# A change to a kernel

A Trainium2 kernel in Tile. Each change is traced through the code before it is run; then its result is given, and at the end why.

## The inputs

From the reference program:

~~~python
D_MODEL = 2048
BATCH = 1
SEQ = 256
DEPTH = 2
GRID_W = 64
CTX_LEN = 256
HEAD_DIM = 128
NA_HEADS = 8
NA_WIDTH = NA_HEADS * HEAD_DIM
NA_KH_MAX = 8
NA_KW = 16
S5_WIDTH = 1024
S5_GROUP = 16
S5_GROUPS = S5_WIDTH // S5_GROUP
S5_STATE = 64
DT_MIN = 1e-3
DT_MAX = 1e-1
GQA_HEADS = 16
GQA_KV_HEADS = 4
GQA_WIDTH = GQA_HEADS * HEAD_DIM
GQA_KV_WIDTH = GQA_KV_HEADS * HEAD_DIM
ROPE_THETA = 10000.0
Q_BLOCK = 128
EVEN_IN = 4 * NA_WIDTH + 2 * S5_WIDTH
EVEN_OUT = NA_WIDTH + S5_WIDTH
ODD_IN = 2 * GQA_WIDTH + 2 * GQA_KV_WIDTH
DN_ALPHA = (2 * DEPTH) ** 0.25
DN_BETA = (8 * DEPTH) ** -0.25
LN_EPS = 1e-6
RMS_EPS = 1e-6
kernel_name = "hybrid_natten_s5_gqa_flow_backbone"
~~~

The reference program's inputs, by name, type and shape:

~~~text
x: float32 [1, 256, 2048]
c: float32 [1, 2048]
ctx: float32 [1, 256, 2048]
c_ctx: float32 [2048]
ada_w: float32 [2, 2048, 6144]
ada_b: float32 [2, 6144]
ln_g: float32 [2, 2048]
ln_b: float32 [2, 2048]
ev_w_in: float32 [1, 2048, 6144]
ev_w_out: float32 [1, 2048, 2048]
na_rpb: float32 [1, 8, 15, 31]
s5_a_re: float32 [1, 2, 64, 64]
s5_a_im: float32 [1, 2, 64, 64]
s5_log_dt: float32 [1, 2, 64]
s5_b_re: float32 [1, 2, 64, 64, 16]
s5_b_im: float32 [1, 2, 64, 64, 16]
s5_c_re: float32 [1, 2, 64, 16, 64]
s5_c_im: float32 [1, 2, 64, 16, 64]
s5_d: float32 [1, 1024]
s5_glu_w: float32 [1, 1024, 1024]
s5_glu_b: float32 [1, 1024]
od_w_in: float32 [1, 2048, 5120]
od_w_out: float32 [1, 2048, 2048]
q_norm_g: float32 [1, 128]
k_norm_g: float32 [1, 128]
~~~

## The kernel

This version passes the check below. Parts that the changes do not touch are left out, as marked.

~~~python
import math
from contextlib import ExitStack
import numpy as np
import concourse.bass as bass
import concourse.tile as tile
from concourse import mybir
from concourse._compat import with_exitstack
from concourse.masks import make_identity
import concourse._compat as _compat
def _warn_once_fixed(msg, *args, **kwargs):
    kwargs.pop("level", None)
    pass
_compat.warn_once_per_call_stack = _warn_once_fixed
_compat.log.warn_once_per_call_stack = _warn_once_fixed
try:
    import concourse.bass as _b
    _b.log.warn_once_per_call_stack = _warn_once_fixed
except Exception:
# ... lines 19 to 25 left out
P = 128
D = 2048
T = 256
NT = 512
KT = D // P
HD = 128
SCALE = HD ** -0.5
ALPHA = 4.0 ** 0.25
EV_IN = 6144
OD_IN = 5120
NAH = 8
G = 64
GH = 32
Q = 8
NC_ = NT // Q
LN_EPS = 1e-6
# ... lines 42 to 51 stand in the diff
    bigp = ctx.enter_context(tc.tile_pool(name="bigp", bufs=1))
    mm = ctx.enter_context(tc.tile_pool(name="mm", bufs=2, space=bass.MemoryType.PSUM))
    bb = ctx.enter_context(tc.tile_pool(name="bb", bufs=6, space=bass.MemoryType.PSUM))
    dr = ctx.enter_context(tc.tile_pool(name="dr", bufs=1, space=bass.MemoryType.DRAM))
    ctx.enter_context(tc.manual_schedule())
    def bank():
        return bb.tile([P, 512], F32, name="b")
    def mbank():
        return mm.tile([P, 512], F32, name="m")
    def act(o, i, f=AF.Copy, **kw):
        return S.activation(o, i, f, **kw)
    ident = const.tile([P, P], F32, name="ident")
    make_identity(nc, ident)
    big_h = bigp.tile([P, KT, NT], F32R, name="big_h")
    big_l = bigp.tile([P, KT, NT], F32R, name="big_l")
    tabs = const.tile([P, 320], F32, name="tabs")
    SY.dma_start(tabs, A["consts"])
# ... lines 69 to 78 left out
    for r0, n, a in ((0, 16, A["c"]), (16, 16, A["c_ctx"]), (32, 16, A["ln_g"]), (48, 16, A["ln_b"]),
                     (64, 8, A["s5_glu_b"]), (72, 1, A["q_norm_g"]), (73, 1, A["k_norm_g"])):
        SY.dma_start(vrow[r0:r0 + n], dram(a, 0, [[P, n], [1, P]]))
    pv = mbank()
    PE.transpose(pv[:, :nrow], vrow, ident[:nrow, :nrow])
    vcol = const.tile([P, nrow], F32, name="vcol")
    V.tensor_copy(vcol, pv[:, :nrow])
    cst = const.tile([P, KT, 32], F32, name="cst")
# ... lines 87 to 99 left out
    mod = [const.tile([P, 2, 2, KT], F32, name=f"mod{l}") for l in range(2)]
    class Stream:
        def __init__(self):
            self.jobs, self.raw, self.tl = [], {}, {}
            self.i = self.nl = self.ns = 0
        def add(self, w, ld, k0, nk, c0, ncol):
            self.jobs.append((w, ld, k0, nk, c0, ncol))
        def load(self):
            w, ld, k0, nk, c0, ncol = self.jobs[self.nl]
            r = wpool.tile([P, 2048], F32, name="wraw")
            SY.dma_start(r[:, :nk * ncol].rearrange("p (k n) -> p k n", k=nk),
                         dram(w, k0 * P * ld + c0, [[ld, P], [P * ld, nk], [1, ncol]]))
            self.raw[self.nl] = r
            self.nl += 1
        def split(self):
            _, _, _, nk, _, ncol = self.jobs[self.ns]
            n = nk * ncol
            r = self.raw.pop(self.ns)
# ... lines 118 to 121 left out
            self.tl[self.ns] = (h[:, :n].rearrange("p (k n) -> p k n", k=nk),
                                l[:, :n].rearrange("p (k n) -> p k n", k=nk))
            self.ns += 1
        def ahead(self, nl):
            while self.nl < min(self.i + nl, len(self.jobs)) and self.nl < self.ns + 2:
                self.load()
        def get(self):
            i = self.i
            self.ahead(2)
            while self.ns < min(i + 2, len(self.jobs)):
                if self.ns >= self.nl:
                    self.load()
                self.split()
                self.ahead(3)
            self.i += 1
            return self.tl.pop(i)
    ws = Stream()
# ... lines 139 to 154 stand in the diff
    def mm3(ps, wh, wl, xh, xl, start, stop):
# ... lines 156 to 162 stand in the diff
        for k in range(nk):
# ... lines 164 to 170 stand in the diff
        for a, ko in enumerate(korder):
            wh, wl = ws.get()
            for t in range(2):
                c = t0 + t * P
                for k in range(8):
                    kk = ko * 8 + k
                    PE.matmul(ps[:, t, :], big_h[:, kk, c:c + P], wh[:, k, :],
                              start=(a == 0 and k == 0 and t == 0), stop=False, skip_group_check=True)
                    PE.matmul(ps[:, t, :], big_h[:, kk, c:c + P], wl[:, k, :],
                              start=False, stop=False, skip_group_check=True)
                    PE.matmul(ps[:, t, :], big_l[:, kk, c:c + P], wh[:, k, :], start=False,
                              stop=(a == 1 and k == 7), skip_group_check=True)
                    if k % 4 == 3:
                        pump()
        return ps
    adw = A["ada_w"]
    adb = A["ada_b"]
    def ada_columns(l, s, ps, row, n, base):
        for q in range(n // P):
            PE.transpose(ps[:, q * P:(q + 1) * P], row[:, q * P:(q + 1) * P], ident)
    def rsqrt(y, v, n, tmp):
        yi = y.bitcast(I32)
        V.tensor_scalar(yi, v.bitcast(I32), 1, None, op0=OP.logical_shift_right)
        V.tensor_scalar(yi, yi, -1.0, float(0x5F3759DF), op0=OP.mult, op1=OP.add)
        for _ in range(4):
            V.tensor_mul(tmp, y, y)
            V.scalar_tensor_tensor(tmp, tmp, -0.5, v, op0=OP.mult, op1=OP.mult)
            V.scalar_tensor_tensor(y, tmp, 1.5, y, op0=OP.add, op1=OP.mult)
    NA_ACC = 6
    UB = 4 * 1024
    for b in range(4):
        ws.add(W_IN, EV_IN, 4 * b, 4, UB, 512)
        ws.add(W_IN, EV_IN, 4 * b, 4, UB + 512, 256)
    for m in range(NA_ACC, 8):
        ws.add(W_IN, EV_IN, 0, KT, UB + m * P, P)
    for m in range(8):
        ws.add(W_IN, EV_IN, 0, KT, 5 * 1024 + m * P, P)
# ... lines 208 to 216 stand in the diff
            for ko in (1, 0):
                ws.add(W_OUT, D, ko * 8, 8, n * 256, 256)
    for half in range(2):
        for n in range(4):
            for ko in (0, 1):
                ws.add(X_IN, OD_IN, ko * 8, 8, 2048 + n * 256, 256)
    for hp in range(8):
        for ko in (0, 1):
            ws.add(X_IN, OD_IN, ko * 8, 8, hp * 256, 256)
        for hh in range(2):
            ws.add(X_IN, OD_IN, 0, KT, 3072 + (2 * hp + hh) * P, P)
    for n in range(8):
        for ko in (0, 1):
            ws.add(X_OUT, D, ko * 8, 8, n * 256, 256)
# ... lines 231 to 236 stand in the diff
        xs, ap_, brow = {}, {}, st.tile([1, 2 * D], F32, name="brow")
        SY.dma_start(brow, dram(adb, 0, [[2 * D, 1], [1, 2 * D]]))
        def load_x(b):
            t = st.tile([P, 4, 512], F32, name="xs")
            for i, a in enumerate((A["ctx"], A["x"])):
                SY.dma_start(t[:, 2 * i:2 * i + 2, :],
                             dram(a, b * 512, [[D, P], [P * D, 2], [1, 512]]))
            xs[b] = t
        def load_ada(b, kq):
            t = st.tile([P, 4, 2, 512], F32, name="adp", bufs=3)
            for s in range(2):
                SY.dma_start(t[:, :, s, :], dram(adw, kq * 4 * P * 3 * D + s * D + b * 512,
                                                 [[3 * D, P], [P * 3 * D, 4], [1, 512]]))
            ap_[b, kq] = t
        apsum = {}
        def ada_piece(b, kq):
            if kq == 0:
                apsum[b] = mbank()
            ps, t = apsum[b], ap_.pop((b, kq))
            for k in range(4):
                for j in range(4):
                    PE.matmul(ps[32 * j:32 * j + 32, :256], cst[:, kq * 4 + k, :],
                              t[:, k, j // 2, (j % 2) * 256:(j % 2) * 256 + 256],
                              start=(kq == 0 and k == 0), stop=False, tile_position=(0, 32 * j))
            if kq == 3:
                for j in range(4):
                    c0 = (j // 2) * D + b * 512 + (j % 2) * 256
                    PE.matmul(ps[32 * j:32 * j + 32, :256], ones, brow[:, c0:c0 + 256],
                              start=False, stop=True, tile_position=(0, 32 * j))
        def ada_done(b):
            ps = apsum.pop(b)
# ... lines 268 to 270 left out
            for q in range(2):
                PE.transpose(pt[:, q * P:(q + 1) * P], row[:, q * P:(q + 1) * P], ident)
# ... lines 273 to 277 left out
        def make_h(b):
            for kk in range(4):
                kt = 4 * b + kk
                ps = mbank()
                for t in range(4):
                    PE.transpose(ps[:, t * P:(t + 1) * P], xs[b][:, t, kk * P:(kk + 1) * P], ident)
                hf = st.tile([P, NT], F32, name="hf", bufs=2)
                for v, o in ((1, 0), (0, T)):
                    act(hf[:, o:o + T], ps[:, o:o + T], AF.Identity, scale=mod[0][:, 1, v, kt:kt + 1],
                        bias=mod[0][:, 0, v, kt:kt + 1])
                V.tensor_copy(big_h[:, kt, :], hf)
                V.tensor_sub(big_l[:, kt, :], hf, big_h[:, kt, :])
        acc = [bank() for _ in range(NA_ACC)]
        def first(b, i, wh, wl):
            ct = i % 4
            for k in range(4):
                kt = 4 * b + k
                mm3(acc[i], wh[:, k, ct * P:(ct + 1) * P], wl[:, k, ct * P:(ct + 1) * P],
                    big_h[:, kt, :], big_l[:, kt, :], kt == 0, kt == KT - 1)
# ... lines 297 to 300 left out
        ws.ahead(2)
        for b in range(4):
# ... lines 303 to 308 left out
            w = ws.get()
            for i in range(NA_ACC):
                if i == 4:
                    w = ws.get()
# ... lines 313 to 321 left out
    gbp = zs.enter_context(tc.tile_pool(name="gbp", bufs=1, side="right", reuse_waits="tile"))
    gb = gbp.tile([P, 8, NT], F32, name="gb")
    uvp = ExitStack()
    uev = uvp.enter_context(tc.tile_pool(name="uev", bufs=2, side="right", reuse_waits="tile"))
    def u_out(m, ps):
        up = uev.tile([P, Q, NC_], F32, name="up")
        act(up, ps.rearrange("p (j i) -> p i j", i=Q))
        GP.dma_start(Ud[m * P:(m + 1) * P, :], up.rearrange("p i j -> p (i j)"))
    for m in range(NA_ACC):
        u_out(m, acc[m])
    for m in range(NA_ACC, 8):
        u_out(m, aform(0, NT))
    uvp.close()
    ev = ph1.enter_context(tc.tile_pool(name="ev", bufs=1, side="right", reuse_waits="tile"))
    def s5_half(hf):
        g0 = hf * GH
        with tc.tile_pool(name=f"sp{hf}", bufs=1, side="right", reuse_waits="tile") as sp:
            yield from s5_body(hf, g0, sp)
    def s5_body(hf, g0, sp):
        sub = ExitStack()
        def subpool(nm):
            sub.close()
            return sub.enter_context(tc.tile_pool(name=f"{nm}{hf}", bufs=1, side="right", reuse_waits="tile"))
        U = sp.tile([P, GH, NC_], F32, name="U")
        St = sp.tile([P, NC_ + 1, 2, GH], F32, name="St")
        pw = sp.tile([P, 10, 2, GH], F32, name="pw")
        l8 = sp.tile([P, 2, GH], F32, name="l8")
        pe_t = sp.tile([P, 10, 2, GH], F32, name="pe_t")
        pd_t = sp.tile([P, 8, 2, GH], F32, name="pd_t")
        bbar = sp.tile([P, 2, GH + 1, 16], F32, name="bbar")
        par = {nm: sp.tile([P, GH, 16], F32, name="p" + nm) for nm in ("s5_c_re", "s5_c_im")}
# ... lines 353 to 379 stand in the diff
            PE.transpose(pa[:, s * GH:(s + 1) * GH], an[:, s].rearrange("g k p -> g (k p)"), ident[:GH, :GH])
        PE.transpose(pa[:16, 64:96], dn, ident[:GH, :GH])
        am = pp.tile([P, 2, GH], F32, name="am")
        act(am.rearrange("p s g -> p (s g)"), pa[:, :64])
        V.memset(dcol, 0.0)
        V.tensor_copy(dcol[:16], pa[:16, 64:96])
        ar, ai = am[:, 0], am[:, 1]
        yield
        def params(nm, isb):
            p = bank()
            t = nat.pop(nm)
            for c in range(16):
                src = t[:, c::16] if isb else t[:, c * P:(c + 1) * P]
                PE.transpose(p[:, c * GH:(c + 1) * GH], src, ident[:GH, :GH])
            o = par[nm] if nm in par else pp.tile([P, GH, 16], F32, name="p" + nm)
            act(o, p.rearrange("p (c g) -> p g c", c=16))
            par[nm] = o
# ... lines 397 to 401 left out
        def tl(nm, k=n):
            if nm not in names:
                names[nm] = pp.tile([P, k], F32, name="d_" + nm)
            return names[nm]
# ... lines 406 to 429 left out
        def vsincos(sn, cn, x, ta, tb, h):
# ... lines 431 to 433 left out
            prev = x
            for i in range(4):
# ... lines 436 to 441 left out
                V.scalar_tensor_tensor(h, ta, -c, prev, op0=OP.mult, op1=OP.add)
                prev = h
# ... lines 444 to 459 left out
        vexp(tl("dt"), ldt, tl("t0"), tl("t1"), tl("t2"))
        yield
        V.tensor_mul(tl("x"), ar, tl("dt"))
        vexp(tl("mag"), tl("x"), tl("t0"), tl("t1"), tl("t2"))
        yield
        V.tensor_mul(tl("x"), ai, tl("dt"))
        vsincos(tl("sn"), tl("cn"), tl("x"), tl("t0"), tl("t1"), tl("t2"))
# ... lines 467 to 471 left out
        den, nr, f = tl("t0"), tl("t1"), pp.tile([P, 2, GH], F32, name="f")
# ... lines 473 to 535 left out
        def drive(bt):
            gs = slice(4 * bt, 4 * bt + 4)
# ... lines 538 to 550 left out
            for g in range(4):
                for s in range(2):
                    o = ps[g // 2].rearrange("p (g s n) -> p g s n", g=2, s=2)[:, g % 2, s]
                    PE.transpose(o, d[:, s, g].rearrange("p c i -> p (c i)"), ident)
            dT = dp.tile([P, 4, 2, P], F32, name="dT", bufs=2)
            for i in range(2):
                act(dT[:, 2 * i:2 * i + 2].rearrange("p g s n -> p (g s n)"), ps[i])
            yield
            pw_ = bank().rearrange("p (g s j) -> p g s j", g=4, s=2)
            for g in range(4):
                for s in range(2):
                    PE.matmul(pw_[:64, g, s], dT[:, g, s, :64], U[:, 4 * bt + g], start=True, stop=True)
                    PE.matmul(pw_[64:, g, s].rearrange("p (b j) -> p b j", b=2), dT[:, g, s, 64:],
# ... lines 564 to 581 stand in the diff
        for j in range(NC_):
            t1 = cp.tile([P, 2, GH], F32, name="sc1", bufs=2)
            t2 = cp.tile([P, 2, GH], F32, name="sc2", bufs=2)
            V.tensor_mul(t1, St[:, j], l8r)
# ... lines 586 to 592 stand in the diff
            tmp = cp.tile([P, 16, 2, GH], F32, name="rtmp")
            act(tmp[64:], sv[:, :16])
            act(sv[:, :16], sv[:, 31:15:-1])
            act(sv[:, 16:], tmp[64:, ::-1])
            yield
        kpl = subpool("s5k")
        V.memset(zk, 0.0)
        V.tensor_copy(zk[:16, 0], ident[:16, :16])
        yout = {}
        def outp(bt):
            gs = slice(4 * bt, 4 * bt + 4)
# ... lines 604 to 621 left out
            for g in range(4):
                PE.matmul(k0[32 * g:32 * g + 32], di[:, g], zk.rearrange("p m c -> p (m c)"),
                          start=True, stop=False, tile_position=(0, 32 * g))
            for s in range(2):
                for g in range(4):
                    c0 = (4 * bt + g) * 16
                    PE.matmul(k0[32 * g:32 * g + 32], bf[:64, s, c0:c0 + 32],
                              e[:64, s, g, 0:8].rearrange("p m c -> p (m c)"),
                              start=False, stop=s == 1, tile_position=(0, 32 * g))
                for g in range(4):
                    c0 = (4 * bt + g) * 16
                    PE.matmul(k1[32 * g:32 * g + 32], bf[64:, s, c0:c0 + 32],
                              e[64:, s, g, 2:10].rearrange("p m c -> p (m c)"),
                              start=s == 0, stop=s == 1, tile_position=(64, 32 * g))
            kp = kpl.tile([P, 240], F32, name="kp", bufs=2)
# ... lines 637 to 649 stand in the diff
                gg = 4 * bt + g
                PE.matmul(py[:, g], tt[:, g], U[:, gg], start=True, stop=False)
                for s in range(2):
                    PE.matmul(py[:, g], e[:, s, g, 1:9].rearrange("p m c -> p (m c)"), St[:, :NC_, s, gg],
# ... lines 654 to 660 stand in the diff
        sub.close()
    def s5_all():
        for hf in range(2):
            yield from s5_half(hf)
    def twosilu(o, ps):
# ... lines 666 to 678 stand in the diff
    with tc.tile_pool(name="glu", bufs=1, side="right", reuse_waits="tile") as gp:
        zf = gp.tile([P, 8, NT], F32, name="zf")
        zh = gp.tile([P, 8, NT], F32R, name="zh")
        zl = gp.tile([P, 8, NT], F32R, name="zl")
# ... lines 683 to 689 stand in the diff
            V.tensor_mul(t, t, yt)
            act(t, t, AF.Tanh, scale=CG)
            act(yt, yt, scale=0.5)
            V.scalar_tensor_tensor(zf[:, m].rearrange("p (j i) -> p i j", i=Q), t, 1.0, yt,
                                   op0=OP.add, op1=OP.mult)
            act(zh[:, m], zf[:, m])
            V.tensor_sub(zl[:, m], zf[:, m], zh[:, m])
        gbh = const.tile([P, 8], F32, name="gbh")
        V.tensor_scalar(gbh, vcol[:, 64:72], 0.5, None, op0=OP.mult)
        for m in range(8):
            ps = aform(0, NT, 8, zh, zl)
            th = gp.tile([P, NT], F32, name="gth", bufs=2)
            act(th, ps, AF.Tanh, scale=0.5, bias=gbh[:, m:m + 1])
            V.scalar_tensor_tensor(gb[:, m], th, 1.0, gb[:, m], op0=OP.add, op1=OP.mult)
            V.tensor_mul(gb[:, m], gb[:, m], zf[:, m])
    ph2 = ExitStack()
    zap = zs.enter_context(tc.tile_pool(name="zap", bufs=1, side="right", reuse_waits="tile"))
    za = zap.tile([P, NAH, NT], F32, name="za")
    ap2 = ph2.enter_context(tc.tile_pool(name="ap2", bufs=2, side="right", reuse_waits="tile"))
    att = ph2.enter_context(tc.tile_pool(name="att", bufs=1, side="right", reuse_waits="tile"))
    def ada_quad(l, s):
        bt = ap2.tile([4, 2, 256], F32, name="abias", bufs=1)
        GP.dma_start(bt, dram(adb, l * 3 * D + s * D, [[256, 4], [1024, 2], [1, 256]]))
        ps = bank()
        for k in range(KT):
            for i in range(2):
                t = ap2.tile([P, 1024], F32, name="aw")
                SY.dma_start(t, dram(adw, (l * D + k * P) * 3 * D + s * D + i * 1024, [[3 * D, P], [1, 1024]]))
                yield
                for j in range(4):
                    PE.matmul(ps[32 * j:32 * j + 32, i * 256:i * 256 + 256], cst[:, k, :], t[:, j * 256:j * 256 + 256],
                              start=(k == 0 and i == 0), stop=False, tile_position=(0, 32 * j), skip_group_check=True)
        for j in range(4):
            PE.matmul(ps[32 * j:32 * j + 32], oh4[:, j], bt.rearrange("j i n -> j (i n)"), start=False, stop=True,
                      tile_position=(0, 32 * j), skip_group_check=True)
# ... lines 725 to 727 left out
        else:
# ... lines 729 to 732 left out
            for q in range(4):
                PE.transpose(pt[:, q * P:(q + 1) * P], row[:, q * P:(q + 1) * P], ident)
            ptv = pt.rearrange("p (i q j v) -> p i q j v", i=2, q=2, j=4)
            for v in range(2):
                for i in range(2):
                    V.tensor_scalar(mod[l][:, s, v, 8 * i:8 * i + 8].rearrange("p (j q) -> p q j", j=4),
                                    ptv[:, i, :, :, v], float(s), None, op0=OP.add)
            yield
    zpad = att.tile([56, P], F32, name="zpad")
    V.memset(zpad, 0.0)
    GP.dma_start(zpad[:, 48:79], dram(A["na_rpb"], 4 * 31, [[15 * 31, NAH], [31, 7], [1, 31]]))
    GP.dma_start(Rd, bass.AP(tensor=zpad.tensor, offset=zpad.offset + 63, ap=[[P, 56], [-1, 64], [1, 64]]))
    def load_bias(h):
# ... lines 746 to 752 stand in the diff
        h = att.tile([P, 512], F32R, name=o + "h", bufs=bufs)
        l = att.tile([P, 512], F32R, name=o + "l", bufs=bufs)
        act(h[:, :n], ps)
        V.tensor_sub(l[:, :n], ps, h[:, :n])
        return h, l
    def softmax_pt(pt, n, name):
        h = att.tile([P, 512], F32R, name=name + "h", bufs=1)
        l = att.tile([P, 512], F32R, name=name + "l", bufs=1)
# ... lines 761 to 771 stand in the diff
        vh, vl = hilo("v", pv_, bufs=1)
        yield
        V.tensor_add(bias.rearrange("p t (k c) -> p t k c", k=4), bias.rearrange("p t (k c) -> p t k c", k=4),
                     negm[:, None, None, :].to_broadcast([P, 2, 4, 64]))
        pl = [bank(), bank()]
        for t in range(2):
            c = T + t * P
            mm3(pl[t], qh[:, c:c + P], ql[:, c:c + P], kh, kl, True, True)
# ... lines 780 to 785 stand in the diff
        mx = att.tile([P, 4], F32, name="mx", bufs=2)
        sm = att.tile([P, 4], F32, name="sm", bufs=2)
        for t in range(2):
            act(pr[:, t, :T], pl[t][:, :T], scale=SCALE)
            V.scalar_tensor_tensor(pr[:, t, T:], pl[t][:, T:], SCALE, bias[:, t], op0=OP.mult, op1=OP.add)
        V.tensor_reduce(mx[:, 0:2], pr, axis=AX.X, op=OP.max)
        V.tensor_reduce(mx[:, 2:4], pc, axis=AX.X, op=OP.max)
        V.tensor_scalar(mx[:, 0:2], mx[:, 0:2], -1.0, None, op0=OP.mult)
        V.tensor_scalar(mx[:, 2:4], mx[:, 2:4], -SCALE, None, op0=OP.mult)
        yield
# ... lines 796 to 806 left out
        for kk in range(2):
            p = bank()
            for k_ in range(2):
                for t in range(2):
                    PE.transpose(p[:, k_ * T + t * P:k_ * T + (t + 1) * P],
                                 pr[:, t, (2 * kk + k_) * P:(2 * kk + k_ + 1) * P], ident)
            pts.append(p)
        p = bank()
        for k_ in range(2):
            for t in range(2):
                PE.transpose(p[:, k_ * T + t * P:k_ * T + (t + 1) * P], pr2[:, t, k_ * P:(k_ + 1) * P], ident)
        pts.append(p)
# ... lines 819 to 825 left out
            s_ = sp_[k_ // 2]
            mm3(po[:, T:], vh[:, k_ * P:(k_ + 1) * P], vl[:, k_ * P:(k_ + 1) * P],
                s_[0][:, k_ % 2], s_[1][:, k_ % 2], k_ == 0, k_ == 3)
        V.tensor_mul(za[:, h], po, gl)
        yield
    def gate_bcast(l, v, dst):
        for j in range(4):
            p = bank()
            PE.matmul(p, sel[32 * j:32 * j + 32, v, :], grow[32 * j:32 * j + 32, l, :], start=True, stop=True,
                      tile_position=(32 * j, 0))
# ... lines 836 to 849 stand in the diff
        c = slice(hf * T, hf * T + T)
        for kt in range(8, 16):
            act(big_h[:, kt, c], gb[:, kt - 8, c], scale=0.25)
            V.scalar_tensor_tensor(big_l[:, kt, c], gb[:, kt - 8, c], 0.25, big_h[:, kt, c], op0=OP.mult, op1=OP.subtract)
        for kt in range(8):
            act(big_h[:, kt, c], za[:, kt, c], scale=0.5)
            V.scalar_tensor_tensor(big_l[:, kt, c], za[:, kt, c], 0.5, big_h[:, kt, c], op0=OP.mult, op1=OP.subtract)
    zs.close()
    ph3 = ExitStack()
    op = ph3.enter_context(tc.tile_pool(name="op", bufs=1, side="right", reuse_waits="tile"))
    gate = op.tile([P, 2, D], F32, name="gate0")
    for v in range(2):
        for _ in gate_bcast(0, v, gate[:, v]):
            pass
    a1 = const.tile([P, 2, KT], F32, name="a1")
    b1 = const.tile([P, 2, KT], F32, name="b1")
# ... lines 866 to 868 left out
        V.tensor_add(b1[:, v], b1[:, v], mod[1][:, 0, v])
    def norm_stats(tt_, st_, mv, n):
        for t in range(2):
            V.bn_aggr(mv[:, t], st_[:, t])
        ve = small.tile([P, 2], F32, name="ve")
        rs = small.tile([P, 2], F32, name="rs")
        tm = small.tile([P, 2], F32, name="tm")
        V.tensor_scalar(ve, mv[:, :, 1], LN_EPS, None, op0=OP.add)
        rsqrt(rs, ve, 2, tm)
        return rs
# ... lines 879 to 885 stand in the diff
            xp = op.tile([P, 2, 256], F32, name="xp", bufs=2)
            GP.dma_start(xp, dram(src, n * 256, [[D, P], [P * D, 2], [1, 256]]))
            ps = bform(hf * T, (1, 0))
            V.tensor_mul(t[:, :, cs], ps, gate[:, v, None, cs].to_broadcast([P, 2, 256]))
            V.scalar_tensor_tensor(t[:, :, cs], xp, ALPHA, t[:, :, cs], op0=OP.mult, op1=OP.add)
            for i in range(2):
                V.bn_stats(st_[:, i, n], t[:, i, cs])
        return t, st_
    def norm_h1(hf, t, st_):
        v = 1 - hf
        mv = op.tile([P, 2, 2], F32, name="mv", bufs=2)
        rs = norm_stats(t, st_, mv, D)
        for i in range(2):
            V.tensor_scalar(t[:, i], t[:, i], mv[:, i, 0:1], rs[:, i:i + 1], op0=OP.subtract, op1=OP.mult)
        if hf == 1:
            GP.dma_start(Nd.rearrange("t p n -> p t n"), t)
        yield
        for k2 in range(8):
            p = bank().rearrange("p (k t n) -> p k t n", k=2, t=2)
            for k_ in range(2):
                kt = 2 * k2 + k_
                for i in range(2):
                    PE.transpose(p[:, k_, i], t[:, i, kt * P:(kt + 1) * P], ident)
            hx = op.tile([P, 2, T], F32, name="hx", bufs=2)
            for k_ in range(2):
                kt = 2 * k2 + k_
                act(hx[:, k_], p[:, k_].rearrange("p t n -> p (t n)"), AF.Identity, scale=a1[:, v, kt:kt + 1],
                    bias=b1[:, v, kt:kt + 1])
            c = slice(hf * T, hf * T + T)
            V.tensor_copy(big_h[:, 2 * k2:2 * k2 + 2, c], hx)
# ... lines 916 to 922 stand in the diff
        pass
    ph3.close()
    ph4 = ExitStack()
    l1 = ph4.enter_context(tc.tile_pool(name="l1", bufs=1, side="right", reuse_waits="tile"))
    kTh = l1.tile([P, 4, NT], F32R, name="kTh")
    kTl = l1.tile([P, 4, NT], F32R, name="kTl")
    vh = l1.tile([P, 4, 512], F32R, name="vh")
    vl = l1.tile([P, 4, 512], F32R, name="vl")
    grows = l1.tile([P, 2, P], F32, name="grows")
    for i, nm in enumerate(("q_norm_g", "k_norm_g")):
        SY.dma_start(grows[:, i], dram(A[nm], 0, [[0, P], [1, P]]))
# ... lines 934 to 941 left out
    w1 = ph4.enter_context(tc.tile_pool(name="w1", bufs=2, side="right", reuse_waits="tile"))
# ... lines 943 to 946 left out
        V.tensor_reduce(ss, sq, axis=AX.X, op=OP.add)
# ... lines 948 to 961 left out
    def k_done(hf, n, ps):
        p4 = ps.rearrange("p t (h d) -> p (t h) d", h=2)
        r = rms(p4)
        kn = w1.tile([P, 4, P], F32, name="kn")
        V.tensor_mul(kn, p4, r[:, :, None].to_broadcast([P, 4, P]))
        kf = w1.tile([P, 2, 2, P], F32, name="kf")
        if hf == 0:
            V.tensor_mul(kf.rearrange("p t h d -> p (t h) d"), kn, grows[:, 1, None, :].to_broadcast([P, 4, P]))
        else:
            rope(kf, kn.rearrange("p (t h) d -> p t h d", t=2), 1)
        yield
        p = bank()
        for h in range(2):
            for t_ in range(2):
                PE.transpose(p[:, h * T + t_ * P:h * T + (t_ + 1) * P], kf[:, t_, h], ident)
        o = slice(hf * T, hf * T + T)
        pv2 = p.rearrange("p (h t) -> p h t", h=2)
        act(kTh[:, 2 * n:2 * n + 2, o], pv2)
        V.tensor_sub(kTl[:, 2 * n:2 * n + 2, o], pv2, kTh[:, 2 * n:2 * n + 2, o])
        yield
    for hf in range(2):
# ... lines 983 to 989 stand in the diff
                act(vh[:, 2 * hf:2 * hf + 2, o], ps)
                V.tensor_sub(vl[:, 2 * hf:2 * hf + 2, o], ps, vh[:, 2 * hf:2 * hf + 2, o])
    drain()
    def l1_pair(hp, qp, gl):
        qs, qf = qp
        p = bank()
        for h in range(2):
            for t_ in range(2):
                PE.transpose(p[:, h * T + t_ * P:h * T + (t_ + 1) * P], qf[:, t_, h], ident)
# ... lines 999 to 1003 left out
        for h in range(2):
            hd = 2 * hp + h
# ... lines 1006 to 1011 left out
            pr = w1.tile([P, 2, NT], F32, name="pr1", bufs=1)
# ... lines 1013 to 1016 left out
            V.scalar_tensor_tensor(mx, mx, -1.0, qs[:, h::2], op0=OP.mult, op1=OP.mult)
            for t_ in range(2):
                act(pr[:, t_], pl[t_], AF.Exp, bias=mx[:, t_:t_ + 1], scale=qs[:, 2 * t_ + h:2 * t_ + h + 1],
# ... lines 1020 to 1025 left out
            for kk in range(2):
                p = bank()
                for k_ in range(2):
                    for t_ in range(2):
                        PE.transpose(p[:, k_ * T + t_ * P:k_ * T + (t_ + 1) * P],
# ... lines 1031 to 1035 left out
                V.tensor_sub(pl_, pv3, ph)
                pts.append((ph, pl_))
            yield
            po = bank()
            for k_ in range(4):
                s_ = pts[k_ // 2]
                o = slice(kv * P, kv * P + P)
                mm3(po[:, :T], vh[:, k_, o], vl[:, k_, o], s_[0][:, k_ % 2], s_[1][:, k_ % 2], k_ == 0, k_ == 3)
            zt = w1.tile([P, T], F32, name="zt")
            V.tensor_mul(zt, po[:, :T], gl[h])
# ... lines 1046 to 1051 stand in the diff
        qs = w1.tile([P, 4], F32, name="qs")
        V.tensor_scalar(qs, r, SCALE, None, op0=OP.mult)
        qf = w1.tile([P, 2, 2, P], F32, name="qf")
        rope(qf, ps.rearrange("p t (h d) -> p t h d", h=2), 0)
        gl = []
        for h in range(2):
            pg = aform(T, T)[:, :T]
            th = w1.tile([P, T], F32, name="th1")
            act(th, pg, AF.Tanh, scale=0.5)
# ... lines 1061 to 1067 stand in the diff
        gate1 = fp.tile([P, D], F32, name="gate1")
        for _ in gate_bcast(1, 0, gate1):
            pass
        t = fp.tile([P, 2, D], F32, name="t1")
        st_ = fp.tile([P, 2, 8, 6], F32, name="st1")
        for n in range(8):
            cs = slice(n * 256, n * 256 + 256)
            xp = fp.tile([P, 2, 256], F32, name="xp1", bufs=2)
            GP.dma_start(xp, dram(Nd, n * 256, [[D, P], [P * D, 2], [1, 256]]))
            gbr = fp.tile([P, 2, 256], F32, name="gbr", bufs=2)
            GP.dma_start(gbr[:, 0], dram(A["ln_g"], n * 256, [[0, P], [1, 256]]))
            GP.dma_start(gbr[:, 1], dram(A["ln_b"], n * 256, [[0, P], [1, 256]]))
# ... lines 1080 to 1084 left out
            for i in range(2):
                V.bn_stats(st_[:, i, n], t[:, i, cs])
        gf = fp.tile([P, 2, D], F32, name="gf")
        GP.dma_start(gf[:, 0], dram(A["ln_g"], D, [[0, P], [1, D]]))
        GP.dma_start(gf[:, 1], dram(A["ln_b"], D, [[0, P], [1, D]]))
        mv = fp.tile([P, 2, 2], F32, name="mv1")
        rs2 = norm_stats(t, st_, mv, D)
        for cc in range(2):
            cs = slice(cc * 1024, cc * 1024 + 1024)
            for i in range(2):
# ... lines 1095 to 1098 left out
                SY.dma_start(dram(out, i * P * D + cc * 1024, [[D, P], [1, 1024]]), t[:, i, cs])
_INS = ["x", "c", "ctx", "c_ctx", "ada_w", "ada_b", "ln_g", "ln_b", "ev_w_in", "ev_w_out", "na_rpb",
        "s5_a_re", "s5_a_im", "s5_log_dt", "s5_b_re", "s5_b_im", "s5_c_re", "s5_c_im", "s5_d",
        "s5_glu_w", "s5_glu_b", "od_w_in", "od_w_out", "q_norm_g", "k_norm_g"]
_OUTS = [((1, 256, 2048), "float32")]
def _constants():
# ... lines 1105 to 1109 left out
    inv = (np.float32(10000.0) ** (-np.arange(32, dtype=np.float32) / np.float32(32))).astype(np.float32)
# ... lines 1111 to 1115 left out
def kernel(**inputs):
# ... lines 1117 to 1120 left out
    for name in _INS:
        a = np.ascontiguousarray(inputs[name])
        arrays[f"in_{name}_dram"] = a
        args[name] = nc.dram_tensor(f"in_{name}_dram", a.shape, mybir.dt.from_np(a.dtype), kind="ExternalInput").ap()
    a = _constants()
    arrays["in_consts_dram"] = a
    args["consts"] = nc.dram_tensor("in_consts_dram", a.shape, F32, kind="ExternalInput").ap()
    (shape, dtype), = _OUTS
    out = nc.dram_tensor("out_0_dram", shape, mybir.dt.from_np(np.dtype(dtype)), kind="ExternalOutput").ap()
# ... lines 1130 to 1133 left out
~~~

## The check

Each version is built for the chip and then run in the instruction-level simulator with its race detector on. The run must end, and the outputs must be finite and agree with the reference within bounds. A version can fail by a data race, a semaphore race, a deadlock, NaN or inf, wrong values, a read of memory that it has not written, or a refusal by the build. The simulator fills memory that was never written with NaN and refuses most reads of bytes that still belong to an earlier tile. Tile gives a tile its slot at its first write; tiles of one tag take their slots in the order in which the code first writes them, while other ready work may be reordered; a deadlock over slots is found when the kernel is built.

## Change 1, to the kernel above

~~~diff
--- before.py
+++ after.py
@@ -42,10 +42,64 @@
 RMS_EPS = 1e-6
 def dram(t, offset, ap):
     return bass.AP(tensor=t.tensor, offset=t.offset + offset, ap=ap)
+class Clock:
+    def __init__(self):
+        self.t = {"pe": 0.0, "dve": 0.0, "act": 0.0}
+        self.last = ("pe", 0.0)
+        self.ready = 0.0
+    def now(self):
+        return self.t["pe"]
+    def add(self, e, cost):
+        if e == "pe":
+            self.t[e] += cost
+        else:
+            le, lt = self.last
+            self.t[e] = max(self.t[e], self.t["pe"], lt if le != e else 0.0) + cost
+        self.last = (e, self.t[e])
+        self.ready = max(self.ready, self.t[e])
+    def wait(self, us):
+        self.ready = max(self.ready, self.t["pe"]) + us
+def _free(ap):
+    n = 1
+    for d in ap.shape[1:]:
+        n *= d
+    return n
+class Timed:
+    def __init__(self, eng, kind, clock):
+        self.eng, self.kind, self.clock = eng, kind, clock
+    def __getattr__(self, name):
+        f = getattr(self.eng, name)
+        kind, clock = self.kind, self.clock
+        def call(*a, **kw):
+            r = f(*a, **kw)
+            if kind == "dma":
+                clock.ready = max(clock.ready, clock.last[1], clock.t["pe"]) + 3.0
+                return r
+            o = a[0]
+            n = _free(o)
+            if kind == "pe":
+                if name == "transpose":
+                    c = 0.108
+                elif a[1].dtype == F32R:
+                    c = max(n, 256) * 0.000422
+                else:
+                    c = 4 * max(n, 64) * 0.00042 / (4 if "tile_position" in kw else 1)
+            elif kind == "dve":
+                two = name in ("tensor_copy", "tensor_scalar", "memset")
+                c = 0.075 + n * (0.00055 if two else 0.00105)
+                if name == "tensor_reduce":
+                    c = 0.075 + _free(a[1]) * 0.00105
+            else:
+                c = 0.1 + n * 0.00084
+            clock.add(kind, c)
+            return r
+        return call
 @with_exitstack
 def backbone(ctx: ExitStack, tc: tile.TileContext, A, out):
     nc = tc.nc
-    V, S, PE, GP, SY = nc.vector, nc.scalar, nc.tensor, nc.gpsimd, nc.sync
+    clock = Clock()
+    V, S, PE = Timed(nc.vector, "dve", clock), Timed(nc.scalar, "act", clock), Timed(nc.tensor, "pe", clock)
+    GP, SY = Timed(nc.gpsimd, "dma", clock), Timed(nc.sync, "dma", clock)
     const = ctx.enter_context(tc.tile_pool(name="const", bufs=1))
     small = ctx.enter_context(tc.tile_pool(name="small", bufs=3))
     wpool = ctx.enter_context(tc.tile_pool(name="wpool", bufs=2))
@@ -139,16 +193,33 @@
     W_IN, W_OUT, W_GLU = A["ev_w_in"], A["ev_w_out"], A["s5_glu_w"]
     X_IN, X_OUT = A["od_w_in"], A["od_w_out"]
     bg = []
-    def pump(n=1):
-        for _ in range(n):
-            for g in list(bg):
-                try:
-                    next(g)
-                except StopIteration:
-                    bg.remove(g)
+    def background(g):
+        bg.append([g, clock.now()])
+        return bg[-1]
+    def force(b, done=lambda: False):
+        while b in bg and not done():
+            step(b)
+    def step(b):
+        clock.ready = clock.now()
+        clock.last = ("pe", clock.now())
+        try:
+            next(b[0])
+            b[1] = clock.ready + 0.2
+        except StopIteration:
+            bg.remove(b)
+    def pump():
+        more = True
+        while more:
+            more = False
+            for b in list(bg):
+                if b[1] <= clock.now():
+                    step(b)
+                    more = True
     def drain():
         while bg:
-            pump()
+            b = min(bg, key=lambda b: b[1])
+            clock.t["pe"] = max(clock.t["pe"], b[1])
+            step(b)
     def seq(*gens):
         for g in gens:
             yield from g
@@ -156,7 +227,7 @@
         PE.matmul(ps, wh, xh, start=start, stop=False)
         PE.matmul(ps, wh, xl, start=False, stop=False)
         PE.matmul(ps, wl, xh, start=False, stop=stop)
-    def aform(t0, n, nk=KT, xh=None, xl=None, rate=1):
+    def aform(t0, n, nk=KT, xh=None, xl=None):
         xh, xl = (big_h, big_l) if xh is None else (xh, xl)
         wh, wl = ws.get()
         ps = mbank()
@@ -164,7 +235,7 @@
             mm3(ps[:, :n], wh[:, k, :], wl[:, k, :], xh[:, k, t0:t0 + n], xl[:, k, t0:t0 + n],
                 k == 0, k == nk - 1)
             if k % 3 == 2:
-                pump(rate)
+                pump()
         return ps
     def bform(t0, korder=(0, 1)):
         ps = mbank().rearrange("p (t n) -> p t n", t=2)
@@ -208,9 +279,11 @@
     for m in range(8):
         ws.add(W_IN, EV_IN, 0, KT, 3 * 1024 + m * P, P)
     for m in range(8):
+        ws.add(W_IN, EV_IN, 0, KT, 2 * 1024 + m * P, P)
+    for m in range(8):
         ws.add(W_GLU, 1024, 0, 8, m * P, P)
     for h in range(NAH):
-        for s in range(3):
+        for s in range(2):
             ws.add(W_IN, EV_IN, 0, KT, s * 1024 + h * P, P)
     for half in range(2):
         for n in range(8):
@@ -231,6 +304,7 @@
     Ud = dr.tile([1024, 512], F32, name="Ud")
     Yd = [dr.tile([P, 512], F32, name=f"Yd{m}") for m in range(8)]
     Gd = [dr.tile([P, 512], F32, name=f"Gd{m}") for m in range(8)]
+    Vd = [dr.tile([P, 512], F32, name=f"Vd{m}") for m in range(8)]
     Nd = dr.tile([2, P, D], F32, name="Nd")
     Rd = dr.tile([NAH * 7, 64, 64], F32, name="Rd")
     with tc.tile_pool(name="st", bufs=1, side="right", reuse_waits="tile") as st:
@@ -353,27 +427,27 @@
         dcol = sp.tile([32, GH], F32, name="dcol")
         zk = sp.tile([32, 8, 16], F32, name="zk")
         pp = subpool("s5p")
-        GP.dma_start(U, dram(Ud, g0 * 16 * 512, [[64, P], [16 * 512, GH], [1, 64]]))
+        SY.dma_start(U, dram(Ud, g0 * 16 * 512, [[64, P], [16 * 512, GH], [1, 64]]))
         nat = {}
         def load_nat(nm):
             t = pp.tile([GH, 2048], F32, name="nat")
             if "_b_" in nm:
-                GP.dma_start(t.rearrange("g (k n) -> g k n", k=2),
+                SY.dma_start(t.rearrange("g (k n) -> g k n", k=2),
                              dram(A[nm], g0 * 1024, [[1024, GH], [G * 1024, 2], [1, 1024]]))
             else:
                 for k in range(2):
-                    GP.dma_start(t.rearrange("g (c k p) -> g c k p", c=16, k=2)[:, :, k],
+                    SY.dma_start(t.rearrange("g (c k p) -> g c k p", c=16, k=2)[:, :, k],
                                  dram(A[nm], (k * G + g0) * 1024, [[1024, GH], [64, 16], [1, 64]]))
             nat[nm] = t
         ldt = pp.tile([P, GH], F32, name="ldt")
         for k in range(2):
-            GP.dma_start(ldt[64 * k:64 * k + 64], dram(A["s5_log_dt"], k * G + g0, [[0, 64], [1, GH]]))
+            SY.dma_start(ldt[64 * k:64 * k + 64], dram(A["s5_log_dt"], k * G + g0, [[0, 64], [1, GH]]))
         an = pp.tile([GH, 2, 2, 64], F32, name="an")
         for s, nm in enumerate(("s5_a_re", "s5_a_im")):
-            GP.dma_start(an[:, s], dram(A[nm], g0 * 64, [[64, GH], [G * 64, 2], [1, 64]]))
+            SY.dma_start(an[:, s], dram(A[nm], g0 * 64, [[64, GH], [G * 64, 2], [1, 64]]))
         load_nat("s5_b_re")
         dn = pp.tile([GH, 16], F32, name="dn")
-        GP.dma_start(dn, dram(A["s5_d"], g0 * 16, [[16, GH], [1, 16]]))
+        SY.dma_start(dn, dram(A["s5_d"], g0 * 16, [[16, GH], [1, 16]]))
         yield
         pa = bank()
         for s in range(2):
@@ -564,18 +638,26 @@
                               revj(U[:, 4 * bt + g]), start=True, stop=True)
             act(St[:, 1:, :, gs].rearrange("p j s g -> p g s j"), pw_)
             yield
-        def both(fs):
+        def both(fs, width=2):
             live = []
             fs = list(fs)
             while fs or live:
-                if fs and len(live) < 2:
-                    live.append(fs.pop(0))
-                for g in list(live):
-                    try:
-                        next(g)
-                    except StopIteration:
-                        live.remove(g)
+                while fs and len(live) < width:
+                    live.append([fs.pop(0), clock.now()])
+                b = min(live, key=lambda b: b[1])
+                if b[1] > clock.now():
+                    clock.ready = b[1]
                     yield
+                    continue
+                clock.ready = clock.now()
+                clock.last = ("pe", clock.now())
+                try:
+                    next(b[0])
+                    b[1] = clock.ready + 0.2
+                except StopIteration:
+                    live.remove(b)
+                clock.ready = clock.now()
+                yield
         yield from both(drive(bt) for bt in range(8))
         cp = subpool("s5c")
         l8r = pw[:, 8, 0][:, None, :].to_broadcast([P, 2, GH])
@@ -586,7 +668,7 @@
             V.tensor_mul(t2, St[:, j, ::-1], l8)
             V.tensor_add(t1, t1, St[:, j + 1])
             V.tensor_add(St[:, j + 1], t1, t2)
-            if j % 3 == 2:
+            if j % 2 == 1:
                 yield
         for b in range(2):
             sv = St[64:, 32 * b:32 * b + 32]
@@ -637,13 +719,12 @@
             act(kp[:, 112:], k0)
             act(kp[:, :112], k1[:, :112])
             V.tensor_add(kp[:, 112:128], kp[:, 112:128], k1[:, 112:])
+            yield
             tt = kpl.tile([P, 4, P], F32, name="tt", bufs=2)
             for g in range(4):
                 src = bass.AP(tensor=kp.tensor, offset=kp.offset + 32 * g * 240 + 112,
                               ap=[[240, 16], [-16, 8], [1, P]])
-                GP.dma_start(tt[:, g], src)
-            yield
-            yield
+                SY.dma_start(tt[:, g], src)
             yield
             py = bank()[:, :256].rearrange("p (g j) -> p g j", g=4)
             for g in range(4):
@@ -654,7 +735,8 @@
                               start=False, stop=s == 1)
             ys = kpl.tile([P, 4, NC_], F32, name="ys", bufs=2)
             act(ys, py)
-            GP.dma_start(dram(Yd[hf * 4 + bt // 2], (bt % 2) * 256, [[512, P], [1, 256]]),
+            yield
+            SY.dma_start(dram(Yd[hf * 4 + bt // 2], (bt % 2) * 256, [[512, P], [1, 256]]),
                          ys.rearrange("p g j -> p (g j)"))
             yield
         yield from both(outp(bt) for bt in range(8))
@@ -666,13 +748,17 @@
         th = ev.tile([P, NT], F32, name="th")
         act(th[:, :ps.shape[1]], ps, AF.Tanh, scale=0.5)
         V.scalar_tensor_tensor(o, th[:, :ps.shape[1]], 1.0, ps, op0=OP.add, op1=OP.mult)
-    bg.append(s5_all())
+    background(s5_all())
     for m in range(8):
-        twosilu(gb[:, m], aform(0, NT, rate=3))
+        twosilu(gb[:, m], aform(0, NT))
     for m in range(8):
         gt = ev.tile([P, NT], F32, name="gt")
-        twosilu(gt, aform(0, NT, rate=3))
+        twosilu(gt, aform(0, NT))
         GP.dma_start(Gd[m], gt)
+    for m in range(8):
+        gt = ev.tile([P, NT], F32, name="gt")
+        act(gt, aform(0, NT))
+        GP.dma_start(Vd[m], gt)
     drain()
     ph1.close()
     CG = math.sqrt(2.0 / math.pi)
@@ -683,7 +769,7 @@
         for m in range(8):
             yt = gp.tile([P, Q, NC_], F32, name="yt", bufs=2)
             for i in range(Q):
-                GP.dma_start(yt[:, i], dram(Yd[m], i * 16 * 512, [[64, 8], [512, 16], [1, 64]]))
+                SY.dma_start(yt[:, i], dram(Yd[m], i * 16 * 512, [[64, 8], [512, 16], [1, 64]]))
             t = gp.tile([P, Q, NC_], F32, name="gt1", bufs=2)
             act(t, yt, AF.Square)
             V.tensor_scalar(t, t, 0.044715, 1.0, op0=OP.mult, op1=OP.add)
@@ -746,7 +832,7 @@
         t = att.tile([P, 2, T], F32, name="bias", bufs=1)
         for qt in range(2):
             for r in range(2):
-                GP.dma_start(t[64 * r:64 * r + 64, qt].rearrange("p (k c) -> p k c", k=4),
+                SY.dma_start(t[64 * r:64 * r + 64, qt].rearrange("p (k c) -> p k c", k=4),
                              dram(Rd, (h * 7 + 3 - 2 * qt - r) * 4096, [[64, 64], [4096, 4], [1, 64]]))
         return t
     def hilo(o, ps, n=512, bufs=1):
@@ -761,11 +847,14 @@
         act(h, pt)
         V.tensor_sub(l, pt, h)
         return h.rearrange("p (k q) -> p k q", k=2), l.rearrange("p (k q) -> p k q", k=2)
-    def na_head(h, q, k, vT):
+    def na_head(h, q, k):
         (qh, ql), (kh, kl) = q, k
         bias = load_bias(h)
         gl = att.tile([P, NT], F32, name="gl")
-        GP.dma_start(gl, Gd[h])
+        SY.dma_start(gl, Gd[h])
+        vT = att.tile([P, NT], F32, name="vT")
+        SY.dma_start(vT, Vd[h])
+        yield
         pv_ = bank()
         for t in range(4):
             PE.transpose(pv_[:, t * P:(t + 1) * P], vT[:, t * P:(t + 1) * P], ident)
@@ -780,6 +869,7 @@
         pc = bank().rearrange("p (t k) -> p t k", t=2)
         for t in range(2):
             mm3(pc[:, t], qh[:, t * P:(t + 1) * P], ql[:, t * P:(t + 1) * P], kh[:, :T], kl[:, :T], True, True)
+        scored.add(h)
         yield
         pr = att.tile([P, 2, NT], F32, name="pr")
         pr2 = att.tile([P, 2, T], F32, name="pr2")
@@ -836,14 +926,16 @@
             act(dst.rearrange("p (i j n) -> p j i n", i=2, j=4)[:, j], p.rearrange("p (i n) -> p i n", i=2))
             yield
     adag = seq(ada_quad(0, 2), ada_quad(1, 0), ada_quad(1, 1), ada_quad(1, 2))
-    bg.append(adag)
+    background(adag)
+    scored = set()
+    prev = None
     for h in range(NAH):
-        q = hilo("q", aform(0, NT))
+        ps = aform(0, NT)
+        force(prev, lambda: h - 1 in scored)
+        q = hilo("q", ps)
         k = hilo("k", aform(0, NT))
-        ps = aform(0, NT)
-        vT = att.tile([P, NT], F32, name="vT")
-        act(vT, ps)
-        bg.append(na_head(h, q, k, vT))
+        force(prev)
+        prev = background(na_head(h, q, k))
     drain()
     ph2.close()
     for hf in range(2):
@@ -879,7 +971,7 @@
     def layer0_half(hf):
         src = (A["ctx"], A["x"])[hf]
         v = 1 - hf
-        t = op.tile([P, 2, D], F32, name="t0")
+        t = op.tile([P, 2, D], F32, name="t0", bufs=2)
         st_ = op.tile([P, 2, 8, 6], F32, name="st0", bufs=2)
         for n in range(8):
             cs = slice(n * 256, n * 256 + 256)
@@ -916,7 +1008,7 @@
             V.tensor_sub(big_l[:, 2 * k2:2 * k2 + 2, c], hx, big_h[:, 2 * k2:2 * k2 + 2, c])
             yield
     t, st_ = layer0_half(0)
-    bg.append(norm_h1(0, t, st_))
+    background(norm_h1(0, t, st_))
     t, st_ = layer0_half(1)
     drain()
     for _ in norm_h1(1, t, st_):
@@ -983,7 +1075,7 @@
         for n in range(4):
             ps = bform(hf * T)
             if n < 2:
-                bg.append(k_done(hf, n, ps))
+                background(k_done(hf, n, ps))
                 pump()
             else:
                 o = slice((n - 2) * 256, (n - 1) * 256)
@@ -1046,6 +1138,7 @@
             act(big_h[:, hd, :T], zt, scale=0.5)
             V.scalar_tensor_tensor(big_l[:, hd, :T], zt, 0.5, big_h[:, hd, :T], op0=OP.mult, op1=OP.subtract)
             yield
+    prev = None
     for hp in range(8):
         ps = bform(T)
         r = rms(ps.rearrange("p t (h d) -> p (t h) d", h=2))
@@ -1061,7 +1154,8 @@
             g_ = w1.tile([P, T], F32, name=f"gl1{h}")
             V.scalar_tensor_tensor(g_, th, 1.0, pg, op0=OP.add, op1=OP.mult)
             gl.append(g_)
-        bg.append(l1_pair(hp, (qs, qf), gl))
+        force(prev)
+        prev = background(l1_pair(hp, (qs, qf), gl))
     drain()
     ph4.close()
     with tc.tile_pool(name="fin", bufs=1, side="right", reuse_waits="tile") as fp:
~~~

### Trace

1. The diff, in order.
- `Clock`, `Timed`: every engine call through `V`, `S`, `PE`, `GP` or `SY` is wrapped to advance a build-time estimate; `GP` and `SY` count as "dma".
- `background`, `force`, `step`, `pump`, `drain`: `bg` holds `[generator, time]`; `pump` runs a step when its time is due.
- `aform` loses `rate`.
- Stream jobs: 8 jobs at 2*1024 added before `W_GLU`; the head jobs drop from 3 to 2.
- `Vd{m}` DRAM tiles added.
- s5 loads (`U`, `nat`, `ldt`, `an`, `dn`) move to `SY`.
- `both` becomes time-driven; the scan yields every 2 trips.
- `outp`: yields moved, `tt` and `Yd` DMAs on `SY`.
- Foreground writes `Vd`; `yt`, bias and `gl` loads move to `SY`; `vT` is loaded inside `na_head`.
- Head loop: `force`, `scored`. `t0` gets `bufs=2`. `k_done` and `l1_pair` use `background`; `l1_pair` adds `force(prev)`.

2. Wrapper. It returns `r` and passes the arguments unchanged, so operands and flags are as before. `o = a[0]` needs a positional output, which every printed compute call gives: `V.bn_aggr(mv[:, t], ...)`, `V.memset(zpad, 0.0)`. `tensor_reduce` and `matmul` read `a[1]`, positional in print too. Calls in left-out lines cannot be checked.

3. Do the loops end? In `pump` a stepped entry gets `clock.ready + 0.2`, above the clock at the end of the step, so it is due again only after PE cost accrues; generators are finite. `drain` takes the minimum and raises `clock.t["pe"]` to it. When `both` finds nothing due it sets `clock.ready = b[1]` and yields; `step` schedules 0.2 later and the next visit finds the entry due. `force` does not advance the clock, so a generator that waits on time could spin there, but it is given only `na_head` and `l1_pair`, whose printed yields wait on no time. With `prev = None`, `None in bg` is false.

4. Weight order. Consumers after u: 8 `gb` forms (5*1024), 8 `gt` forms (3*1024), then 8 `act(gt, aform(0, NT))` forms. The jobs run 5*1024, 3*1024, 2*1024, `W_GLU`, then q and k per head. Each head makes two `aform` calls, at 0*1024 and 1*1024. For h = 0, 3 and 7 the counts agree. The 2*1024 columns were the old s = 2, which is v. `big_h` still holds layer 0's h, since its next writes come after `ph2.close()`.

5. `Vd`: who writes it before the read? `GP.dma_start(Vd[m], gt)` runs for m = 0..7 before the first `na_head`; `SY.dma_start(vT, Vd[h])` names the same DRAM tile, so Tile records the read after the write and waits on its completion. The two sit on different queues; the Trainium skill's DMA page says that queue placement is not a substitute for the wait anyway and that the full semaphore count is the ordering. `gt` has one slot: each `act` follows the previous DMA in program order and can wait for its release.

6. Can the s5 loads on `SY` overtake the `Ud` writes on `GP`? `dram(Ud, ...)` keeps `tensor=t.tensor`, so the access remains visible to the same tracking. Legality: all printed tiles are F32 on both sides, so no cast is asked of the hardware path, which the skill's DMA page ties to GpSimd. `U` has 128*32 = 4096 runs of 256 bytes, 256 per engine at k = 16, far below 65,535. `tt[:, g]` has 128 runs of 512 bytes; its source takes 16 partitions from dim 0 and moves by -16 inside a row of 240: offsets 112 down to 0, ending at 112 + 127 = 239. In bounds.

7. `both`: formerly the second generator started one round late; now `while fs and len(live) < width` admits two together, so gen 0 and gen 1 can each do stage 1 before either does stage 2. Does a one-slot tile cross a yield? Printed tiles: `dT`, `kp`, `tt` and `ys` all have `bufs=2`. `ys` now lives across the new yield before its DMA, but at most two generators are live, so two slots suffice; a third starts only after one has ended. `e` already lived across the old three yields beside a second generator, so it needed two slots before. The lines that allocate `d`, `di` and part of the `outp` head are left out, so their slot counts stay unseen.

8. Banks, 6 of tag `b`. In `drive`, `ps` is read by `act` before the yield, and so is `pw_`. In `outp`, `k0` and `k1` are read into `kp` before the new yield, and `py` into `ys` before its yield. None of these waits across a switch in print. In the attention phase `ada_quad` keeps one bank throughout, and only one head is live: `pl` 2, `pc` 1, total 4; later `pts` 3 plus `po`, total 5 with the ada bank, if the score banks are drained in lines 796-806, left out. Within six.

9. Head tiles: `qh` has one slot. Before `hilo("q", ps)` of head h, `force(prev, ...)` runs head h-1 past `scored.add`, which follows both the `pl` and `pc` products, the last printed uses of q and k. So `qh`, then `kh`, can be replaced while softmax goes on. `force(prev)` then finishes that head before the next starts, so `gl`, `vT`, `bias`, `pr` and `vh` never have two claimants. `vT` is filled before the yield and read after it. For h = 7 the last head is finished by `drain()`.

10. `t0`: half 1 writes its first `t` after one `bform`, while `norm_h1(0)` may not have finished. Two slots cover this. Extra: 2*2048*4 = 16 KiB. Printed sum: `big_h` and `big_l` 64, `wraw` 16, gate 16, `t0` 32, `xp` 4, `hx` 4 = 136 KiB, plus the split weights, about 32 if they match `wraw`, and small constants: near 170 to 185 against about 208. Not close. `norm_h1(0)` writes columns 0..255 while `bform(T)` reads 256..511: disjoint.

11. `k_done` holds `ps`, one of two `mm` banks. `pump()` follows at once with a time equal to `now()`, so stage 1 runs immediately and `kn` is the last reader of `ps`. `kf` (2 slots) crosses a yield. The third `k_done` comes four forms later, each 96 products at 0.108, about 10 us of clock, so the first has had time for its two later steps.

12. `l1_pair`: `qs`, `qf`, `gl10`, `gl11` for hp are written before `force(prev)`, so pairs hp-1 and hp coexist, two slots each; pair hp-2 was forced to its end during hp-1. Its writes go to `big_h[:, hd, :T]` while the foreground reads from T on.

13. Weighing: no fault is certain on the printed lines. The riskiest new access is the simultaneous start in `both`, closed in print by `bufs=2` on `dT`, `kp`, `tt` and `ys`, but resting on unseen slot counts for `d` and `di`; a one-slot tile there could give a slot deadlock at build. Next is reuse of `qh` and `kh`, closed by `scored` and `force(prev)`. The forecast is a pass.

Verdict before the run: it passes the check (chance of passing: 80 in 100).

### Result

The version passed the check.

## Why change 1 passed

A near version deadlocked:

~~~text
DeadlockException: Deadlock detected!
Tile xp_9817 (needed by I-9818, InstDMACopy from kernel.py::74) is waiting for a slot of tag 'xp' (without tag= or offset=, a tile's tag is its name) of pool 'op' (bufs=2); all of that tag's slots are held by xp_9534, xp_9682.
Tile t0_9532 (needed by I-9678, InstTensorTensor from kernel.py::74) is waiting for a slot of tag 't0' (without tag= or offset=, a tile's tag is its name) of pool 'op' (bufs=1); all of that tag's slots are held by t0_8610.
[cut]
~~~

From that version to this one:

~~~diff
--- before.py
+++ after.py
@@ -972,5 +972,5 @@
         src = (A["ctx"], A["x"])[hf]
         v = 1 - hf
-        t = op.tile([P, 2, D], F32, name="t0")
+        t = op.tile([P, 2, D], F32, name="t0", bufs=2)
         st_ = op.tile([P, 2, 8, 6], F32, name="st0", bufs=2)
         for n in range(8):
~~~

The easiest place to break is half 1 of layer 0. `background(norm_h1(0, t, st_))` leaves a generator whose `PE.transpose(p[:, k_, i], t[:, i, kt * P:(kt + 1) * P], ident)` still reads half 0's `t`, while `layer0_half(1)` writes a new one with `V.tensor_mul(t[:, :, cs], ps, ...)`. The line that keeps it right is `t = op.tile([P, 2, D], F32, name="t0", bufs=2)`.

In the near version, `t0_9532` waits for the single slot held by `t0_8610`, and both `xp` slots are held by `xp_9534` and `xp_9682`.

The likely chain: `tc.manual_schedule()` fixes each engine's order, so the blocked `tensor_mul` holds up the weight split traced behind it, and `PE` stops in the second `bform`, which needs that split. `pump` now runs steps by the clock. By the `Timed` costs a `k2` step takes at least about 3 us with pump spacing, and eight of them outlast two `bform`s of about 10.4 us each. The last transposes then fall after the second `bform`, behind the matmuls at which `PE` stops. The message does not show that last link; it is cut. The third `xp` in the message fits.

The deciding rule, from the message: a tile waits for a free slot of its tag. The pacing comes from the code.

The trace in hindsight. Step 10 decided it: "`norm_h1(0)` may not have finished. Two slots cover this." The near run, with half 0's `t0` still held, bears out the first half; the pass with `bufs=2` bears out the second. Step 10 stopped short of the chain through the fixed order of the engines. The sums recount: 136 KiB of printed buffers, 96 products per `bform`, 256 runs per engine for `U`.

Step 13 ranked the joint start in `both` as the riskiest place. The near run shows that `t0` was the place one line from a deadlock.

Steps 7, 8 and 10 rested partly on left-out lines: the slots of `d` and `di`, the score banks, and the split-weight tiles, whose size step 10 guessed. The pass settles these doubts for the check; the chip was not run.

To carry over. When background work changes from a fixed rate to clock pacing, find each one-slot tile it still reads while the foreground writes the next of that tag, and count how many foreground passes its last read can slip behind, against the slots of every pool those passes hold.
